# A change to a kernel

A Trainium2 kernel in raw Bass. Each change is traced through the code before it is run; then its result is given, and at the end why.

## The inputs

From the reference program:

~~~python
D_MODEL = 1024
BATCH = 1
SEQ = 2048
DEPTH = 1
CHUNK = 64
MIX_WIDTH = D_MODEL
ATTN_WIDTH = MIX_WIDTH // 2
HEAD_DIM = 64
N_Q_HEADS = ATTN_WIDTH // HEAD_DIM
N_KV_HEADS = 2
GQA_GROUP = N_Q_HEADS // N_KV_HEADS
WINDOW = 128
WINDOW_CHUNKS = WINDOW // CHUNK
ROPE_DIM = HEAD_DIM // 4
ROPE_THETA = 500000.0
HGRN_WIDTH = MIX_WIDTH - ATTN_WIDTH
HGRN_EXPAND = 128
HGRN_HEADS = HGRN_WIDTH // HGRN_EXPAND
HGRN_DK = HGRN_EXPAND
HGRN_DV = HGRN_WIDTH // HGRN_HEADS
D_FF = -(-8 * D_MODEL // (3 * 256)) * 256
RMS_EPS = 1e-6
NEG_INF = -1e30
Q_A = N_Q_HEADS * HEAD_DIM
KV_A = N_KV_HEADS * HEAD_DIM
IN_WIDTH = Q_A + 2 * KV_A + 4 * HGRN_WIDTH
SPLIT_POINTS = (Q_A, Q_A + KV_A, Q_A + 2 * KV_A, Q_A + 2 * KV_A + HGRN_WIDTH, Q_A + 2 * KV_A + 2 * HGRN_WIDTH, Q_A + 2 * KV_A + 3 * HGRN_WIDTH)
kernel_name = 'hymba_swa_sink_hgrn2_block'
_drawn_inputs = setup_inputs
def setup_inputs(seed: int = 0) -> dict:
    key = jax.random.key(seed)
    ks = jax.random.split(key, 12)
    def nrm(k, shape, scale):
        return jax.random.normal(k, shape, jnp.float32) * scale
    return {
        'x': nrm(ks[0], (BATCH, SEQ, D_MODEL), 1.0),
        'w_in': nrm(ks[1], (DEPTH, D_MODEL, IN_WIDTH), D_MODEL ** -0.5),
        'w_out': nrm(ks[2], (DEPTH, MIX_WIDTH, D_MODEL), MIX_WIDTH ** -0.5),
        'norm1_w': 1.0 + nrm(ks[3], (DEPTH, D_MODEL), 0.02),
        'norm2_w': 1.0 + nrm(ks[4], (DEPTH, D_MODEL), 0.02),
        'q_norm_w': 1.0 + nrm(ks[5], (DEPTH, HEAD_DIM), 0.02),
        'k_norm_w': 1.0 + nrm(ks[6], (DEPTH, HEAD_DIM), 0.02),
        'attn_sinks': nrm(ks[7], (DEPTH, N_Q_HEADS), 0.5),
        'hgrn_lb_logits': nrm(ks[8], (DEPTH + 1, HGRN_WIDTH), 0.5),
        'hgrn_gnorm_w': 1.0 + nrm(ks[9], (DEPTH, HGRN_DV), 0.02),
        'w_gate_up': nrm(ks[10], (DEPTH, D_MODEL, 2 * D_FF), D_MODEL ** -0.5),
        'w_down': nrm(ks[11], (DEPTH, D_FF, D_MODEL), D_FF ** -0.5),
    }
def setup_inputs(seed=0):
    import zlib
    import numpy as np
    out = dict(_drawn_inputs(seed))
    spreads = {}
    factors = {'norm1_w': 4.594,
     'norm2_w': 12.67,
     'q_norm_w': 8.0,
     'k_norm_w': 8.0,
     'attn_sinks': 8.0,
     'hgrn_gnorm_w': 5.866}
    for name, (base, spread) in spreads.items():
        noise = np.random.default_rng([zlib.crc32(name.encode()), seed]).standard_normal(out[name].shape)
        drawn = base * np.exp(spread * noise) if base else spread * noise
        out[name] = __import__('jax').numpy.asarray(drawn.astype(out[name].dtype))
    for name, factor in factors.items():
        out[name] = (out[name] * factor).astype(out[name].dtype)
    return out
~~~

## The kernel

This version passes the check below. Parts that the changes do not touch are left out, as marked.

~~~python
from contextlib import ExitStack
import numpy as np
import concourse.bass as bass
from concourse import mybir
F32 = mybir.dt.float32
F32R = mybir.dt.float32r
BF16 = mybir.dt.bfloat16
U32 = mybir.dt.uint32
ALU = mybir.AluOpType
ACT = mybir.ActivationFunctionType
AX = mybir.AxisListType
P = 128
SEQ, D = 2048, 1024
KT = D // P
CHUNK = 64
HD = 64
N_Q, N_KV = 8, 2
SLOTS = N_Q + N_KV
ROPE = HD // 4
HG = 4
D_FF = 2816
FT = D_FF // P
EPS = 1e-6
NEG = -1e30
TB = 512
NB = SEQ // TB
TT = TB // P
NC = TB // CHUNK
WC = 256
TH = 1024
HT = TH // P
CHUNKS = [("KV", 512, 256), ("QA0", 0, 256), ("QA1", 256, 256), ("F0", 1280, 128), ("F1", 1408, 128),
          ("Q01", 768, 256), ("I01", 1792, 256), ("G01", 2304, 256), ("F23", 1536, 256), ("Q23", 1024, 256),
          ("I23", 2048, 256), ("G23", 2560, 256)]
NW = len(CHUNKS) + D // WC
FIRST_HEAD = {"F0": 0, "F1": 1, "F23": 2, "Q01": 0, "Q23": 2}
HALF_CHUNKS = [n for n, c in enumerate(CHUNKS) if c[2] < WC]
WHOLE_CHUNKS = [n for n in range(NW) if n not in HALF_CHUNKS]
def chunk_name(n):
    return CHUNKS[n][0] if n < len(CHUNKS) else f"WO{n - len(CHUNKS)}"
def chunk_groups(n):
    name = chunk_name(n)
    return CHUNKS[n][2] // P if name in FIRST_HEAD else TT
GROUPS_TO = [sum(chunk_groups(m) for m in range(n)) for n in range(NW + 1)]
N_GROUPS = GROUPS_TO[NW]
CHUNK_AT = {chunk_name(n): n for n in range(NW)}
def block_steps():
    at = {}
    def after(name, group, *steps):
        at.setdefault((name, group), []).extend(steps)
# ... lines 51 to 110 left out
STEPS = block_steps()
def of_next_block(step):
    return step[0] in ("sq", "n1a", "n1b", "xT") or step[0] in ("split_hi", "split_lo") and step[1] == NW
def left_out(step, b):
    return of_next_block(step) if b == NB - 1 else step[0] == "mix"
LAST_YT_AT = 3
TR_KINDS = ("qT", "pt", "kt", "ds", "yt", "xT")
TR_USES = [s for s in STEPS if s[0] in TR_KINDS]
assert len(TR_USES) % 2 == 0
class Signal:
    def __init__(self, nc, ctx, name, per_pass, ahead=0):
        self.sem = ctx.enter_context(nc.semaphore(name))
        self.per_pass, self.ahead = per_pass, ahead
    def upto(self, n_pass, k):
        return n_pass * self.per_pass + (k + self.ahead)
class Places:
    def __init__(self, nc, at=0):
        self.nc, self.at = nc, at or (nc.sbuf_base + 63) // 64 * 64
    def put(self, name, shape, dt, at=None):
        size = int(np.prod(shape[1:])) * (2 if dt == BF16 else 4)
        offset = self.at if at is None else at
        if at is None:
            self.at += (size + 31) // 32 * 32
            assert self.at <= self.nc.sbuf_usable_end, (name, self.at)
        return self.nc.alloc_sbuf_tensor_at(name, list(shape), dt, offset=offset)
class Kept:
    def __init__(self, nc, ctx):
# ... lines 138 to 140 left out
        self.w_stage, self.stage_at = [], []
# ... lines 142 to 148 left out
        self.gu_loaded, self.first_hx_loaded = ctx.enter_context(nc.semaphore("gu_loaded0")), ctx.enter_context(nc.semaphore("first_hx_loaded"))
# ... lines 150 to 163 left out
def store_mixed(eng, hc, half, p, x, t, mixed, before, stored):
    to = hc[half].rearrange("b r q c -> r q b c")[:, p]
    eng.wait_ge(mixed, before + 1)
    eng.dma_start(to[:, 0:2], x[:, 0, :].rearrange("r (b c) -> r b c", b=2)).then_inc(stored, 16)
    eng.wait_ge(mixed, before + 2)
    eng.dma_start(to[:, 2:4], x[:, 1, :].rearrange("r (b c) -> r b c", b=2)).then_inc(stored, 16)
    eng.wait_ge(mixed, before + 3)
    eng.dma_start(to[:, 4:7], t[:]).then_inc(stored, 16)
def three_passes(pe, out, stationary, moving, tiles=range(KT), before=None, adds=False, ends=KT - 1):
    for k in tiles:
        if before is not None:
            before(k)
        pe.matmul(out, stationary[0](k), moving[0](k), start=(k == 0 and not adds), stop=False, skip_group_check=adds)
        pe.matmul(out, stationary[0](k), moving[1](k), start=False, stop=False, skip_group_check=adds)
        last = pe.matmul(out, stationary[1](k), moving[0](k), start=False, stop=(k == ends), skip_group_check=adds)
    return last
def build_phase_a(nc, ctx, dram, x_mid, hc, kept):
    def sem(name):
        return ctx.enter_context(nc.semaphore(name))
    def signal(name, per_pass, ahead=0):
        return Signal(nc, ctx, name, per_pass, ahead)
    ident, mid_ms = kept.ident, kept.mid_ms
    mem = Places(nc, kept.end)
    put = mem.put
# ... lines 188 to 261 left out
    def bank(name):
        return ctx.enter_context(nc.psum_tensor(name, [P, 512], F32))
# ... lines 264 to 338 left out
        kind = chunk_name(n)[:2] if chunk_name(n)[:2] in ("KV", "QA", "WO") else chunk_name(n)[0]
# ... lines 340 to 347 left out
        def load(n):
            m = n % NW
            if m in HALF_CHUNKS:
                sp.dma_start(w_stage[n % 2][:, :, 0:P], dram["w_half"][HALF_CHUNKS.index(m)]).then_inc(w_loaded[n % 2], 16)
            else:
                sp.dma_start(w_stage[n % 2][:, :, :], dram["w_whole"][WHOLE_CHUNKS.index(m)]).then_inc(w_loaded[n % 2], 16)
        first = dram["x_pad"][0].rearrange("(t p) d -> p t d", p=P)
# ... lines 355 to 361 left out
        def load_mix(p):
            if p > 0:
                sp.wait_ge(hc_stored, 48 * p)
            sp.dma_start(mix_x[:], mid_pairs[0, p]).then_inc(mix_in, 16)
# ... lines 366 to 388 left out
        def wait(sem, value):
            pool.wait_ge(sem, value)
            pool.sem_inc(pool_waited, 1)
        def load_rope(b):
            pool.dma_start(rope[:], dram["rope"][b:b + 1].rearrange("o p t c -> p (o t) c")).then_inc(rope_loaded, 16)
        def load_block(b):
            pool.dma_start(x_in[:], dram["x_pad"][b:b + 1].rearrange("o (t p) d -> p (o t) d", p=P)).then_inc(x_loaded, 16)
            load_rope(b)
# ... lines 397 to 406 left out
        def power(out, in_, width, ready, done, value, shape=None):
            pool.drain()
            pool.wait_ge(ready.sem, value)
            pool.tensor_tensor(out, in_, neg_half[:, 0:width], ALU.pow).then_inc(done.sem, 1)
# ... lines 411 to 417 left out
            def load_res(c, b=b):
                pool.dma_start(x_res[c % 2][:], x_cols[b:b + 1, :, :, c, :].rearrange("o p t n -> p (o t) n")).then_inc(xr_loaded[c % 2], 16)
            def store_res(c, b=b):
                wait(mid_squared.sem, mid_squared.upto(b, TT * (c + 1)))
                pool.dma_start(mid_cols[b:b + 1, :, :, c, :].rearrange("o p t n -> p (o t) n"), x_res[c % 2][:]).then_inc(xr_stored[c % 2], 16)
# ... lines 423 to 464 left out
        def split(b, n):
            s = n % 2
            loaded = b * (16 * NW // 2) + 16 * ((n + 1) // 2 + (1 - s))
            act.wait_ge(w_loaded[s], loaded)
            if n >= 1:
                act.wait_ge(pj_full.sem, pj_full.upto(b, GROUPS_TO[max(n - 1, 0)]))
            cols = P if n % NW in HALF_CHUNKS else WC
            act.activation(w_hi[s][:, :, 0:cols], w_stage[s][:, :, 0:cols], ACT.Copy).then_inc(w_hi_ready.sem, 1)
        def square_x(b, t):
            act.drain()
            if t == 0:
                act.wait_ge(x_loaded, b * 16 + 16)
            last = act.activation(junk[:], x_in[:, t, :], ACT.Square, accum_out=ss[:, t:t + 1])
            if t == TT - 1:
                last.then_inc(ss_ready.sem, 1)
        def evacuate_x(b, k, use, bank):
            act.wait_ge(tr_full.sem, tr_full.upto(b, use + 1))
            act.activation(hT_hi[:, k, :], bank[:], ACT.Copy, scale=n1w[:, k:k + 1]).then_inc(h_hi_ready.sem, 1)
# ... lines 483 to 495 left out
            def use_exp_table():
                if table[0] != "exp":
                    act.preload_act_table_set("natural_log_exp_and_others")
                table[0] = "exp"
# ... lines 500 to 611 left out
        def transpose_x(b, k, use, bank):
            if k == 0:
                pe.wait_ge(xn_ready.sem, xn_ready.upto(b, 1))
            for t in range(TT):
                last = pe.transpose(bank[:, t * P:(t + 1) * P], x_in[:, t, k * P:(k + 1) * P], ident[:])
            last.then_inc(tr_full.sem, 1)
        def bank_read(b, use):
            if use >= 2:
                read, index = tr_read[TR_USES[use - 2][0]]
                pe.wait_ge(read.sem, read.upto(b, index(TR_USES[use - 2])))
        def transpose_y(b, h, use):
            pe.wait_ge(y_nat_ready.sem, y_nat_ready.upto(b, h + 1))
            bank_read(b, use)
            for t in range(TT):
                last = pe.transpose(tr[use % 2][:, t * P:(t + 1) * P], y_nat[:, t, :], ident[:])
            last.then_inc(tr_full.sem, 1)
# ... lines 628 to 775 left out
    def _(dve):
        def split(b, n):
            s = n % 2
            cols = P if n % NW in HALF_CHUNKS else WC
            dve.wait_ge(w_hi_ready.sem, w_hi_ready.upto(b, n))
            dve.tensor_tensor(w_lo[s][:, :, 0:cols], w_stage[s][:, :, 0:cols], w_hi[s][:, :, 0:cols].bitcast(F32), ALU.subtract).then_inc(w_lo_ready.sem, 1)
        def mean_square_x(b):
            dve.wait_ge(ss_ready.sem, ss_ready.upto(b, 1))
            dve.tensor_scalar(ss[:], ss[:], 1.0 / D, EPS, ALU.mult, ALU.add).then_inc(ms_ready.sem, 1)
        def scale_x(b, t):
            if t == 0:
                dve.wait_ge(x_rs_ready.sem, x_rs_ready.upto(b, 1))
            last = dve.tensor_scalar(x_in[:, t, :], x_in[:, t, :], x_rs[:, t:t + 1], None, ALU.mult)
            if t == TT - 1:
                last.then_inc(xn_ready.sem, 1)
        def low_part(out, ps, weight, hi, ready):
            dve.scalar_tensor_tensor(out=out, in0=ps, scalar=weight, in1=hi.bitcast(F32), op0=ALU.mult, op1=ALU.subtract).then_inc(ready.sem, 1)
        def evacuate_x(b, k, bank):
            dve.wait_ge(h_hi_ready.sem, h_hi_ready.upto(b, k + 1))
            low_part(hT_lo[:, k, :], bank[:], n1w[:, k:k + 1], hT_hi[:, k, :], hT_ready)
# ... lines 796 to 822 left out
        for b in range(NB):
            use = 0
            for step in STEPS:
# ... lines 826 to 830 left out
                elif kind == "proj" and chunk_name(step[1])[:2] == "WO":
# ... lines 832 to 835 left out
                    dve.wait_ge(pj_full.sem, pj_full.upto(b, GROUPS_TO[n] + g + 1))
                    dve.tensor_tensor(x_res[c % 2][:, g, :], x_res[c % 2][:, g, :], pj[(GROUPS_TO[n] + g) % 2][:, 0:WC], ALU.add).then_inc(res_done.sem, 1)
                elif kind == "qn1":
                    t = step[1]
                    dve.wait_ge(q_sq_ready.sem, q_sq_ready.upto(b, t + 1))
                    dve.tensor_reduce(q_ss[:, t, :], qk_sq[:], AX.X, ALU.add)
                    dve.drain()
                    dve.tensor_scalar(q_ss[:, t, :], q_ss[:, t, :], 1.0 / HD, EPS, ALU.mult, ALU.add).then_inc(q_ms_ready.sem, 1)
                elif kind == "qn2":
                    t = step[1]
# ... lines 846 to 862 left out
                    dve.drain()
                    dve.tensor_tensor(q[:, :, 0:ROPE], rope_u[:], rope_v[:], ALU.add).then_inc(qk_ready.sem, 1)
                elif kind == "ha":
                    h = step[1]
                    dve.wait_ge(f_ready.sem, f_ready.upto(b, h + 1))
                    dve.tensor_scalar(f_gate[h][:], f_gate[h][:], one_less_lb[:, h:h + 1], lb[:, h:h + 1], ALU.mult, ALU.add).then_inc(fg_ready.sem, 1)
                elif kind == "hb":
                    h, s = step[1], step[1] % 2
# ... lines 871 to 879 left out
                    dve.tensor_tensor(k_end[s][:].rearrange("p (c s) -> p c s", s=CHUNK),
                                      chunks[:, :, CHUNK - 1:CHUNK].broadcast_to([P, NC, CHUNK]), chunks, ALU.subtract).then_inc(b_ready.sem, 1)
                elif kind == "hc":
                    h, s = step[1], step[1] % 2
# ... lines 884 to 889 left out
                elif kind == "sm1":
# ... lines 891 to 900 left out
                    dve.tensor_scalar(neg_top[:, s, :], top[:, s, :], -1.0, None, ALU.mult)
                    dve.tensor_tensor(sink_less[:, s, :], sink[:, kv, :], top[:, s, :], ALU.subtract).then_inc(sink_less_ready.sem, 1)
                elif kind == "sm2":
                    u, s = step[1], step[1] % 2
# ... lines 905 to 908 left out
                    dve.drain()
                    dve.tensor_tensor(prob[s][:], prob[s][:], denom[:, s, :, None].broadcast_to([P, 4, P]), ALU.mult).then_inc(prob_ready.sem, 1)
                elif kind == "pv":
                    t = step[1]
                    dve.wait_ge(yA_hi_ready.sem, yA_hi_ready.upto(b, t + 1))
                    split_cols = "p j (c q) -> p j c q"
                    dve.tensor_tensor(yA_lo[:, :, t * P:(t + 1) * P].rearrange(split_cols, c=2),
                                      pvb[:].rearrange("p (c j q) -> p j c q", c=2, j=4),
                                      yA_hi[:, :, t * P:(t + 1) * P].rearrange(split_cols, c=2).bitcast(F32), ALU.subtract).then_inc(yA_ready.sem, 1)
                elif kind == "att":
                    h = step[1]
# ... lines 920 to 932 left out
                elif kind == "on1":
                    h = step[1]
                    dve.wait_ge(o_sq_ready.sem, o_sq_ready.upto(b, h + 1))
                    dve.tensor_scalar(o_ss[:], o_ss[:], 1.0 / P, EPS, ALU.mult, ALU.add).then_inc(o_ms_ready.sem, 1)
                elif kind == "on2":
                    h = step[1]
                    dve.wait_ge(o_rs_ready.sem, o_rs_ready.upto(b, h + 1))
                    dve.tensor_tensor(y_nat[:], hb[:].rearrange("p (t c) -> p t c", c=P), o_rs[:, :, None].broadcast_to([P, TT, P]), ALU.mult).then_inc(hb_read.sem, 1)
                elif kind == "on3":
                    h = step[1]
# ... lines 943 to 967 left out
            dve.drain()
            dve.tensor_scalar(mid_ms[:, b * TT:(b + 1) * TT], mid_sum[:], 1.0 / D, EPS, ALU.mult, ALU.add).then_inc(mid_ready.sem, 1)
PRODUCTS = ("P1", "P6", "P5", "P2", "P7", "P3", "P4")
RIGHT = ("B11", "T2", "T1", "B21", "T3", "B22", "T4")
HC = ("B11", "B21", "T3", "B22", "T1", "T2", "T4")
LEFT = {"P1": (1, 0), "P6": (1, 1), "P5": (1, 2), "P2": (2, 0), "P7": (2, 2), "P3": (2, 3), "P4": (2, 1)}
BANK = {"P1": "A", "P6": "B", "P5": "C", "P2": "A", "P7": "B", "P3": "C", "P4": "D"}
ADDS = ("P2", "P7", "P3")
UNITS = 2 * FT
NP = len(PRODUCTS)
PAIRS = 4
K2 = KT // 2
TURNS = {(0, i): (0, i + 2) for i in range(5)}
TURNS.update({(FT - 1, i): (1, i - 1) for i in range(1, 7)})
TURNS[(FT, 0)] = (1, 6)
MIX_AT = (4, 7, 10, 13)
PAIRS_FF = FT // 2
TILES = 8
STAGES = ("P1", "P6", "P7", "P2", "P5", "P3", "P4")
A_SUMS = ("A11", "S2", "S3", "A12", "S1", "S4", "A22")
W_BLOCKS = ("B22", "B12", "B11", "B21")
W_SPAN = {"P1": (2, 1), "P6": (0, 3), "P7": (0, 2), "P2": (3, 1), "P5": (1, 2), "P3": (0, 1), "P4": (0, 4)}
ADDS_ON = ("P6", "P7", "P3")
INTO = {"P1": ("C11",), "P6": ("C12",), "P7": ("C21", "C22"), "P2": ("C11",), "P5": ("C22",), "P3": ("C12",), "P4": ("C21",)}
LAST_INTO = {"P2": "C11", "P5": "C22", "P3": "C12", "P4": "C21"}
FIRST_STAGES = 3
RES_SEMS = 4
STEPS_DOWN = TILES * len(STAGES)
def weight_batches():
    batches = []
    for s, name in enumerate(STAGES):
        n = max(4 // W_SPAN[name][1], 1)
        firsts = range(0, PAIRS_FF, n)
        for j, k in enumerate(firsts):
            at = None if s == 0 else TILES * (s - 1) + j * 6 // len(firsts)
            batches.append((s, k, min(n, PAIRS_FF - k), at))
    return batches
BATCHES = weight_batches()
FIRST_BATCHES = [b for b, batch in enumerate(BATCHES) if batch[3] is None]
def batches_at(step):
    return [b for b, batch in enumerate(BATCHES) if batch[3] == step]
def batch_of(s, k):
    return next(b for b, (stage, first, n, _) in enumerate(BATCHES) if stage == s and first <= k < first + n)
def first_into(step):
    return INTO[STAGES[step // TILES]] if step < TILES * FIRST_STAGES else ()
def residuals_to(step):
    return sum(len(first_into(n)) for n in range(step % RES_SEMS, step + 1, RES_SEMS))
def sums_before(step):
    return sum(len(INTO[STAGES[n // TILES]]) for n in range(step))
def done(unit, product):
    return NP * unit + PRODUCTS.index(product) + 1
class Ffn:
    def __init__(self, nc, ctx, dram, x_mid, hc, out, kept):
        self.dram = dram
        self.ident, self.mid_ms, self.rs = kept.ident, kept.mid_ms, kept.rs
        mem = Places(nc, kept.end)
        put = mem.put
# ... lines 1025 to 1035 left out
        mixed_w_at = mem.at
# ... lines 1037 to 1047 left out
        self.t_hi, self.t_lo = [], []
        for g in range(6):
            kept_k = 4 if g % 3 < 2 else PAIRS_FF - 8
            self.t_hi.append(put(f"b_t_hi{g}", [P, kept_k, 512], F32R, at=h_at[g]))
            self.t_lo.append(put(f"b_t_lo{g}", [P, kept_k, 512], F32R, at=h_at[g] + 8192))
        self.raw = [put(f"b_raw{i}", [P, 4, 512], F32, at=kept.stage_at[i]) for i in range(2)]
        sum_size = PAIRS_FF * P * 4
        self.s_hi, self.s_lo = [], []
        for i, at in enumerate((mixed_w_at, w1_at)):
            self.s_hi.append(put(f"b_s_hi{i}", [P, PAIRS_FF, P], F32R, at=at))
            self.s_lo.append(put(f"b_s_lo{i}", [P, PAIRS_FF, P], F32R, at=at + sum_size))
        self.s_stage = [put(f"b_s_stage{i}", [P, PAIRS_FF, P], F32, at=at) for i, at in enumerate((mixed_w_at + 24576 - sum_size, mixed_w_at + 2 * sum_size))]
        spare = [h_at[2] + 6144, h_at[2] + 8192 + 6144, h_at[5] + 6144, h_at[5] + 8192 + 6144]
        homes = {"C11": [h_at[6] + 2048 * g for g in range(TILES)], "C12": [w2_at + 2048 * g for g in range(TILES)],
                 "C22": [tail_at + 2048 * g for g in range(TILES)],
                 "C21": spare + [tail_at + 2048 * (TILES + g) for g in range(4)]}
        self.c = {name: [put(f"b_{name}_{g}", [P, 512], F32, at=at) for g, at in enumerate(homes[name])] for name in homes}
        self.hx_bank = [ctx.enter_context(nc.psum_tensor(f"b_hx_bank{s}", [P, D], F32)) for s in range(2)]
        self.bank = {name: ctx.enter_context(nc.psum_tensor(f"b_bank_{name}", [P, 512], F32)) for name in "ABCD"}
        self.down = [self.hx_bank[i // 2][:, (i % 2) * 512:(i % 2 + 1) * 512] for i in range(4)] + [self.bank[name][:] for name in "ABCD"]
        self.hc = hc
        self.s_dram = nc.dram_tensor("a_sums", [len(STAGES), 2, 4, P, PAIRS_FF, P], F32, kind="Internal").ap()
        self.mid_pairs = x_mid.rearrange("(h two q p) d -> h q p two d", h=2, two=2, q=PAIRS, p=P)
        self.mid_tiles = x_mid.rearrange("(h two t p) (n c) -> two n h t p c", h=2, two=2, t=4, p=P, n=2)
        self.out_tiles = out.rearrange("(h two t p) (n c) -> two n h t p c", h=2, two=2, t=4, p=P, n=2)
        def sem(name):
            return ctx.enter_context(nc.semaphore(name))
        self.n2w_in, self.first_hx_loaded = sem("b_n2w_in"), kept.first_hx_loaded
# ... lines 1076 to 1086 left out
        self.up_half_ready = sem("up_half_ready")
        self.silu_ready = [sem(f"silu_ready{i}") for i in range(2)]
        self.a_ready, self.sums_ready = sem("a_ready"), sem("sums_ready")
        self.a_stored = [[sem(f"a_stored{odd}{i}") for i in range(2)] for odd in range(2)]
        self.sum_stored = [sem(f"sum_stored{i}") for i in range(2)]
        self.t_loaded = [sem(f"t_loaded{i}") for i in range(2)]
        self.t_mixed, self.t_hi_ready, self.t_ready = sem("t_mixed"), sem("t_hi_ready"), sem("t_ready")
        self.s_loaded = [sem(f"s_loaded{i}") for i in range(2)]
        self.s_hi_ready, self.s_ready = sem("s_hi_ready"), sem("s_ready")
        self.step_done = sem("step_done")
        self.c_loaded = [sem(f"c_loaded{i}") for i in range(RES_SEMS)]
        self.c_added, self.y_stored = sem("c_added"), sem("y_stored")
def wait_from(eng, semaphore, value):
    if value > 0:
        eng.wait_ge(semaphore, value)
def build_ffn(nc, ctx, dram, x_mid, hc, out, kept):
# ... lines 1103 to 1105 left out
    def _(sp):
        def load_weights(unit):
            if unit >= 2:
                sp.wait_ge(f.w2_ready, 2 * (unit - 2) + 1)
            sp.dma_start(f.gu_stage[unit % 2][:], dram["w_gu"][unit % FT]).then_inc(f.gu_loaded[unit % 2], 16)
        def store(name, unit, tile, stored):
            to = f.s_dram[A_SUMS.index(name), unit // FT].rearrange("t p j c -> p t j c")[:, :, unit % FT // 2, :]
            sp.dma_start(to, tile[:].rearrange("p (t c) -> p t c", c=P)).then_inc(stored, 16)
        def store_a(unit):
            pair = unit // 2
            if unit % 2 == 0:
                sp.wait_ge(f.a_ready, 2 * unit + 1)
                store("A11", unit, f.a[0][0], f.a_stored[0][0])
                sp.wait_ge(f.sums_ready, 4 * pair + 1)
                store("S3", unit, f.gate[1], f.sum_stored[1])
            else:
                sp.wait_ge(f.a_ready, 2 * unit + 1)
                store("A12", unit, f.a[1][0], f.a_stored[1][0])
                sp.wait_ge(f.a_ready, 2 * unit + 2)
                store("A22", unit, f.a[1][1], f.a_stored[1][1])
                sp.wait_ge(f.sums_ready, 4 * pair + 2)
                store("S1", unit, f.a[0][1], f.a_stored[0][1])
                sp.wait_ge(f.sums_ready, 4 * pair + 3)
                store("S2", unit, f.gate[0], f.sum_stored[0])
                sp.wait_ge(f.sums_ready, 4 * pair + 4)
                store("S4", unit, f.gate[1], f.sum_stored[1])
        def load_sums(n):
            s, g = n // TILES, n % TILES
            if n == 0:
                sp.wait_ge(f.hx_full, 2 * 2 * NP)
            elif n == 1:
                sp.wait_ge(f.w2_ready, 2 * UNITS)
            else:
                sp.wait_ge(f.s_ready, n - 1)
            if s == 0 and g in (0, 4):
                sp.wait_ge(f.a_stored[0][0], 16 * PAIRS_FF * (g // 4 + 1))
            sp.dma_start(f.s_stage[n % 2][:], f.s_dram[s, g // 4, g % 4]).then_inc(f.s_loaded[n % 2], 16)
        def load_raw(b):
            s, k, n, _ = BATCHES[b]
            first, blocks = W_SPAN[STAGES[s]]
            if b == 0:
                sp.wait_ge(f.w2_ready, 2 * (UNITS - 1))
            elif b == 1:
                sp.wait_ge(f.hx_full, 2 * 2 * NP)
            else:
                sp.wait_ge(f.t_ready, b - 1)
            sp.dma_start(f.raw[b % 2][:, 0:n * blocks, :].rearrange("p (k b) c -> p k b c", b=blocks),
                         dram["w_dn"][k:k + n, :, first:first + blocks, :].rearrange("k p b c -> p k b c")).then_inc(f.t_loaded[b % 2], 16)
        def load_residual(n):
            for name in first_into(n):
                g = n % TILES
                sp.dma_start(f.c[name][g][:], f.mid_tiles[int(name[1]) - 1, int(name[2]) - 1, g // 4, g % 4]).then_inc(f.c_loaded[n % RES_SEMS], 16)
        load_weights(1)
        sp.dma_start(f.n2w[:], dram["n2w"]).then_inc(f.n2w_in, 16)
        for unit in range(UNITS):
            if unit + 2 < UNITS:
                load_weights(unit + 2)
            if unit == UNITS - 1:
                load_raw(0)
                load_raw(1)
                load_sums(0)
            if unit > 0:
                store_a(unit - 1)
        load_sums(1)
        load_raw(2)
        load_sums(2)
        load_raw(3)
        load_raw(4)
        sp.wait_ge(f.product_done, done(UNITS - 1, "P4"))
        for n in range(3):
            load_residual(n)
        store_a(UNITS - 1)
        for n in range(STEPS_DOWN):
# ... lines 1179 to 1188 left out
            if STAGES[n // TILES] in LAST_INTO:
                name, g = LAST_INTO[STAGES[n // TILES]], n % TILES
                sp.wait_ge(f.c_added, sums_before(n + 1))
                sp.dma_start(f.out_tiles[int(name[1]) - 1, int(name[2]) - 1, g // 4, g % 4], f.c[name][g][:]).then_inc(f.y_stored, 16)
        sp.wait_ge(f.y_stored, 16 * 4 * TILES)
    @blk.gpsimd
    def _(pool):
        def load_mix(p):
            if p == 0:
                pool.wait_ge(f.hx_full, 2 * NP)
            else:
                pool.wait_ge(f.hc_stored, 48 * p)
            pool.dma_start(f.mix_x[:], f.mid_pairs[1, p]).then_inc(f.mix_in, 16)
        def load_hx(half, q):
            if q >= 2:
                pool.wait_ge(f.hx_full, 2 * (NP * half + q - 1))
            pool.dma_start(f.hx[q % 2][:], f.hc[half, HC.index(RIGHT[q])]).then_inc(f.hx_loaded[q % 2], 16)
        for q in range(1, NP):
            load_hx(0, q)
# ... lines 1208 to 1218 left out
    def _(act):
        def w1_high(unit):
            act.wait_ge(f.gu_loaded[unit % 2], 16 * (unit // 2 + 1))
            if unit > 0:
                act.wait_ge(f.product_done, done(unit - 1, "P5"))
            act.activation(f.w1_hi[:, 0, :], f.gu_stage[unit % 2][:, 1, :], ACT.Copy).then_inc(f.w1_hi_ready, 1)
            act.wait_ge(f.mixed_w_ready, unit + 1)
            act.activation(f.w1_hi[:, 1:3, :], f.mixed_w[:, 0:2, :], ACT.Copy).then_inc(f.w1_hi_ready, 1)
        def w2_high(unit):
            if unit > 0:
                act.wait_ge(f.product_done, done(unit - 1, "P4"))
            act.activation(f.w2_hi[:, 0:2, :], f.gu_stage[unit % 2][:, 2:4, :], ACT.Copy).then_inc(f.w2_hi_ready, 1)
            act.activation(f.w2_hi[:, 2:4, :], f.mixed_w[:, 2:4, :], ACT.Copy).then_inc(f.w2_hi_ready, 1)
        def h_high(half, q):
            for part in range(2):
                at = 2 * (NP * half + q) + part
                act.wait_ge(f.hx_full, at + 1)
                if half and part == 0:
                    act.wait_ge(f.product_done, NP * (FT - 1) + q + 1)
                act.activation(f.h_hi[q][:, 2 * part:2 * part + 2, :], f.hx_bank[part][:].rearrange("p (k c) -> p k c", c=512), ACT.Copy).then_inc(f.h_hi_ready, 1)
        def turned(unit, i):
            if (unit, i) in TURNS:
                h_high(*TURNS[(unit, i)])
        def high_weights(b):
            s, k, n, _ = BATCHES[b]
            blocks = W_SPAN[STAGES[s]][1]
            if s == 0:
                act.wait_ge(f.product_done, done(UNITS - 1, ("P1", "P6", "P5")[k // 4]))
            elif s == 1:
                act.wait_ge(f.product_done, done(UNITS - 1, "P4"))
            else:
                act.wait_ge(f.step_done, TILES * (s - 1))
            if blocks == 1:
                act.wait_ge(f.t_loaded[b % 2], 16 * (b // 2 + 1))
            else:
                act.wait_ge(f.t_mixed, sum(W_SPAN[STAGES[BATCHES[i][0]]][1] > 1 for i in range(b + 1)))
            full = f.raw[b % 2][:, 0:n * blocks, :].rearrange("p (k b) c -> p k b c", b=blocks)[:, :, 0, :]
            act.activation(f.t_hi[3 * (s % 2) + k // 4][:, k % 4:k % 4 + n, :], full, ACT.Copy).then_inc(f.t_hi_ready, 1)
        def high_sums(n):
            if n == 0:
                act.wait_ge(f.w2_ready, 2 * UNITS)
            elif n == 1:
                act.wait_ge(f.product_done, done(UNITS - 1, "P5"))
            else:
                act.wait_ge(f.step_done, n - 1)
            act.wait_ge(f.s_loaded[n % 2], 16 * (n // 2 + 1))
            act.activation(f.s_hi[n % 2][:], f.s_stage[n % 2][:], ACT.Copy).then_inc(f.s_hi_ready, 1)
        w1_high(0)
        h_high(0, 0)
        w2_high(0)
        h_high(0, 1)
        for unit in range(UNITS):
            if unit > 0:
                w2_high(unit)
                turned(unit - 1, 6)
            act.wait_ge(f.product_done, done(unit, "P1"))
            wait_from(act, f.u3_ready, unit)
            act.activation(f.s1[:], f.bank["A"][:], ACT.Copy).then_inc(f.s1_ready, 1)
            turned(unit, 0)
            turned(unit, 1)
            if unit == UNITS - 1:
                high_weights(0)
                high_sums(0)
                high_weights(1)
            act.wait_ge(f.product_done, done(unit, "P5"))
            wait_from(act, f.up_half_ready, 2 * unit)
            act.activation(f.s5[:], f.bank["C"][:], ACT.Copy).then_inc(f.s5_ready, 1)
            turned(unit, 2)
            if unit + 1 < UNITS:
                w1_high(unit + 1)
            act.wait_ge(f.product_done, done(unit, "P2"))
            wait_from(act, f.a_ready, 2 * unit - 1)
            wait_from(act, f.sum_stored[0], 16 * (unit // 2))
# ... lines 1292 to 1307 left out
    def _(pe):
        def turn(half, q):
            for part in range(2):
                at = NP * half + q
                wait_from(pe, f.h_ready, 2 * (at - 1) + part + 1)
                if part == 0:
                    if at == 0:
# ... lines 1315 to 1352 left out
        def down(n):
# ... lines 1354 to 1357 left out
            if s > 0:
                pe.wait_ge(f.c_added, sums_before(n - TILES + 1))
            elif g == 4:
                pe.wait_ge(f.silu_ready[0], UNITS)
# ... lines 1362 to 1368 left out
            for k in range(PAIRS_FF):
                if g == 0:
                    pe.wait_ge(f.t_ready, batch_of(s, k) + 1)
                t_hi, t_lo = f.t_hi[x + k // 4][:, k % 4, :], f.t_lo[x + k // 4][:, k % 4, :]
                pe.matmul(out, s_hi[:, k, :], t_hi, start=(k == 0 and not adds), stop=False, skip_group_check=adds)
# ... lines 1374 to 1378 left out
        for unit in range(UNITS):
# ... lines 1380 to 1386 left out
    def _(dve):
        def low(out, full, hi, ready):
            dve.tensor_tensor(out, full, hi.bitcast(F32), ALU.subtract).then_inc(ready, 1)
        def mix(p):
            if p == 0:
                dve.wait_ge(f.rs_ready, 1)
                dve.wait_ge(f.n2w_in, 16)
            dve.wait_ge(f.mix_in, 16 * (p + 1))
            for part in range(2):
                mix_tokens(dve, f.mix_x, f.mix_t, f.rs, HT + p, f.n2w, f.mixed, part)
        def mix_weights(unit):
            w, s = f.gu_stage[unit % 2], f.mixed_w
            dve.wait_ge(f.gu_loaded[unit % 2], 16 * (unit // 2 + 1))
            wait_from(dve, f.w1_ready, 2 * unit)
            wait_from(dve, f.w2_ready, 2 * unit)
            dve.tensor_tensor(s[:, 1, :], w[:, 0, :], w[:, 3, :], ALU.add)
            dve.tensor_tensor(s[:, 2, :], w[:, 1, :], w[:, 0, :], ALU.subtract)
            dve.drain()
            dve.tensor_tensor(s[:, 0, :], s[:, 1, :], w[:, 1, :], ALU.subtract)
            dve.drain()
            dve.tensor_tensor(s[:, 3, :], w[:, 2, :], s[:, 0, :], ALU.subtract).then_inc(f.mixed_w_ready, 1)
        def w1_low(unit):
            dve.wait_ge(f.w1_hi_ready, 2 * unit + 1)
            low(f.w1_lo[:, 0, :], f.gu_stage[unit % 2][:, 1, :], f.w1_hi[:, 0, :], f.w1_ready)
            dve.wait_ge(f.w1_hi_ready, 2 * unit + 2)
            low(f.w1_lo[:, 1:3, :], f.mixed_w[:, 0:2, :], f.w1_hi[:, 1:3, :], f.w1_ready)
        def w2_low(unit):
            dve.wait_ge(f.w2_hi_ready, 2 * unit + 1)
            low(f.w2_lo[:, 0:2, :], f.gu_stage[unit % 2][:, 2:4, :], f.w2_hi[:, 0:2, :], f.w2_ready)
            dve.wait_ge(f.w2_hi_ready, 2 * unit + 2)
            low(f.w2_lo[:, 2:4, :], f.mixed_w[:, 2:4, :], f.w2_hi[:, 2:4, :], f.w2_ready)
        def h_low(half, q):
            for part in range(2):
                dve.wait_ge(f.h_hi_ready, 2 * (NP * half + q) + part + 1)
                low(f.h_lo[q][:, 2 * part:2 * part + 2, :], f.hx_bank[part][:].rearrange("p (k c) -> p k c", c=512), f.h_hi[q][:, 2 * part:2 * part + 2, :], f.h_ready)
        def turned(unit, i):
            if (unit, i) in TURNS:
                h_low(*TURNS[(unit, i)])
        def up_halves(unit):
            dve.wait_ge(f.u3_ready, unit + 1)
            a, stored = f.a[unit % 2], f.a_stored[unit % 2]
            dve.wait_ge(f.product_done, done(unit, "P4"))
            wait_from(dve, stored[0], 16 * (unit // 2))
            dve.tensor_tensor(a[0][:], f.u3[:], f.bank["D"][:], ALU.subtract).then_inc(f.up_half_ready, 1)
            dve.wait_ge(f.s5_ready, unit + 1)
            wait_from(dve, stored[1], 16 * (unit // 2))
            dve.tensor_tensor(a[1][:], f.u3[:], f.s5[:], ALU.add).then_inc(f.up_half_ready, 1)
        def a_products(unit):
            a = f.a[unit % 2]
            for i in range(2):
                dve.wait_ge(f.up_half_ready, 2 * unit + i + 1)
                dve.wait_ge(f.silu_ready[i], unit + 1)
                dve.tensor_tensor(a[i][:], a[i][:], f.gate[i][:], ALU.mult).then_inc(f.a_ready, 1)
        def a_sums(unit):
            even, odd = f.a
            dve.wait_ge(f.a_ready, 2 * unit + 2)
            if unit % 2 == 0:
                dve.tensor_tensor(f.gate[1][:], even[0][:], even[1][:], ALU.subtract).then_inc(f.sums_ready, 1)
            else:
                at = 4 * (unit // 2)
                dve.wait_ge(f.sums_ready, at + 1)
                dve.tensor_tensor(even[1][:], even[1][:], odd[1][:], ALU.add).then_inc(f.sums_ready, 1)
                dve.wait_ge(f.sums_ready, at + 2)
                dve.tensor_tensor(f.gate[0][:], even[1][:], even[0][:], ALU.subtract).then_inc(f.sums_ready, 1)
                dve.wait_ge(f.sums_ready, at + 3)
                dve.tensor_tensor(f.gate[1][:], odd[0][:], f.gate[0][:], ALU.subtract).then_inc(f.sums_ready, 1)
        def weights(b):
            s, k, n, _ = BATCHES[b]
            blocks = W_SPAN[STAGES[s]][1]
            parts = f.raw[b % 2][:, 0:n * blocks, :].rearrange("p (k b) c -> p k b c", b=blocks)
            full = parts[:, :, 0, :]
            if blocks > 1:
                dve.wait_ge(f.t_loaded[b % 2], 16 * (b // 2 + 1))
                for i in range(1, blocks):
                    if i > 1:
                        dve.drain()
                    last = dve.tensor_tensor(full, full, parts[:, :, i, :], (ALU.subtract, ALU.add, ALU.subtract)[i - 1])
                last.then_inc(f.t_mixed, 1)
            g, rows = 3 * (s % 2) + k // 4, slice(k % 4, k % 4 + n)
            dve.wait_ge(f.t_hi_ready, b + 1)
            low(f.t_lo[g][:, rows, :], full, f.t_hi[g][:, rows, :], f.t_ready)
        def low_sums(n):
            dve.wait_ge(f.s_hi_ready, n + 1)
            low(f.s_lo[n % 2][:], f.s_stage[n % 2][:], f.s_hi[n % 2][:], f.s_ready)
        def add_sums(n):
            s, g = n // TILES, n % TILES
            name = STAGES[s]
            dve.wait_ge(f.step_done, n + 1)
            if n < TILES * FIRST_STAGES:
                dve.wait_ge(f.c_loaded[n % RES_SEMS], 16 * residuals_to(n))
            for into in INTO[name]:
                c = f.c[into][g][:]
                dve.tensor_tensor(c, c, f.down[g], ALU.subtract if name == "P4" else ALU.add).then_inc(f.c_added, 1)
        mix_weights(0)
        w1_low(0)
# ... lines 1482 to 1484 left out
        for unit in range(UNITS):
# ... lines 1486 to 1492 left out
            dve.wait_ge(f.s1_ready, unit + 1)
            dve.wait_ge(f.product_done, done(unit, "P6"))
            wait_from(dve, f.silu_ready[1], unit)
            dve.tensor_tensor(f.u2[:], f.s1[:], f.bank["B"][:], ALU.add).then_inc(f.u2_ready, 1)
            turned(unit, 1)
            if unit > 0:
# ... lines 1499 to 1509 left out
            if unit in MIX_AT:
                mix(MIX_AT.index(unit))
            wait_from(dve, f.up_half_ready, 2 * unit)
            dve.wait_ge(f.product_done, done(unit, "P7"))
            dve.tensor_tensor(f.u3[:], f.s1[:], f.bank["B"][:], ALU.add).then_inc(f.u3_ready, 1)
            turned(unit, 4)
            dve.wait_ge(f.u2_ready, unit + 1)
            dve.wait_ge(f.product_done, done(unit, "P3"))
            dve.tensor_tensor(f.u2[:], f.u2[:], f.bank["C"][:], ALU.add).then_inc(f.late_gate_ready, 1)
            turned(unit, 5)
        weights(2)
        up_halves(UNITS - 1)
        a_products(UNITS - 1)
        a_sums(UNITS - 1)
        for n in range(STEPS_DOWN):
            if n + 1 < STEPS_DOWN:
                low_sums(n + 1)
# ... lines 1527 to 1529 left out
def build(nc, dram, out):
    x_mid = nc.dram_tensor("x_mid", [SEQ, D], F32, kind="Internal").ap()
    hc = nc.dram_tensor("hc", [2, len(HC), P, PAIRS, 512], F32, kind="Internal").ap()
    with ExitStack() as both:
        kept = Kept(nc, both)
        with ExitStack() as ctx:
            build_phase_a(nc, ctx, dram, x_mid, hc, kept)
        with ExitStack() as ctx:
            build_ffn(nc, ctx, dram, x_mid, hc, out, kept)
def rope_table():
    half = ROPE // 2
    inv = np.float32(500000.0) ** (-np.arange(half, dtype=np.float32) * np.float32(2.0) / np.float32(ROPE))
    angle = np.arange(SEQ, dtype=np.float32)[:, None] * inv[None, :].astype(np.float32)
    c, s = np.cos(angle).astype(np.float32), np.sin(angle).astype(np.float32)
    table = np.concatenate([c, c, -s, s], axis=1).reshape(NB, TT, P, 4 * half).transpose(0, 2, 1, 3)
    return np.ascontiguousarray(table)
def laid_out(x, w_in, w_out, norm1_w, norm2_w, q_norm_w, k_norm_w, attn_sinks, hgrn_lb_logits, hgrn_gnorm_w,
# ... lines 1547 to 1551 left out
    rows = np.concatenate([heads.transpose(1, 0, 2, 3).reshape(N_Q * HD, D), w_out[N_Q * HD:]])
# ... lines 1553 to 1558 left out
    return {
# ... lines 1560 to 1565 left out
        "qk_weight_T": np.tile(np.concatenate([np.ones((2, ROPE), np.float32), qk_weight[:, ROPE:]], axis=1).T, (2, 1)),
# ... lines 1567 to 1575 left out
def kernel(**inputs):
    import concourse.bacc as bacc
    from concourse.bass_utils import run_bass_kernel_spmd
    nc = bacc.Bacc("TRN2", target_bir_lowering=False, num_devices=1)
    arrays = {k: np.ascontiguousarray(a) for k, a in laid_out(**inputs).items()}
    dram = {k: nc.dram_tensor(k, a.shape, mybir.dt.from_np(a.dtype), kind="ExternalInput").ap() for k, a in arrays.items()}
    out = nc.dram_tensor("y", (SEQ, D), F32, kind="ExternalOutput").ap()
    build(nc, dram, out)
    r = run_bass_kernel_spmd(nc, [arrays], core_ids=[0])
    return r.results[0]["y"].reshape(1, SEQ, D)
~~~

## The check

Each version is built for the chip and then run in the instruction-level simulator with its race detector on. The run must end, and the outputs must be finite and agree with the reference within bounds. A version can fail by a data race, a semaphore race, a deadlock, NaN or inf, wrong values, a read of memory that it has not written, or a refusal by the build. The simulator fills memory that was never written with NaN and refuses most reads of bytes that still belong to an earlier tile. The race detector takes semaphore waits and drains, with what follows from them, as order. Queue order serves between TensorE's matmuls and transposes, except in the row-tile case below; on another engine it does not order a compute instruction's write after an earlier compute instruction's read, whatever the distance. It also counts as data races, when nothing orders them, two engines on one PSUM bank and 32-partition quadrant, reads included; two matmuls from different row tiles of one tiling mode into one bank and quadrant; and two Pool instructions in which different Q7 cores both read or both write the same 16 partitions, the cores being counted from each operand's start partition. A wait on an engine's compute instruction covers its earlier compute instructions. Most reads of SBUF or PSUM bytes last written under another tensor's name are refused, padding included.

## Change 1, to the kernel above

~~~diff
--- before.py
+++ after.py
@@ -986,7 +986,9 @@
 STAGES = ("P1", "P6", "P7", "P2", "P5", "P3", "P4")
 A_SUMS = ("A11", "S2", "S3", "A12", "S1", "S4", "A22")
 W_BLOCKS = ("B22", "B12", "B11", "B21")
-W_SPAN = {"P1": (2, 1), "P6": (0, 3), "P7": (0, 2), "P2": (3, 1), "P5": (1, 2), "P3": (0, 1), "P4": (0, 4)}
+W_SUMS = ("T1", "T2", "T3", "T4")
+RIGHT_OF = {"P1": "B11", "P6": "T2", "P7": "T3", "P2": "B21", "P5": "T1", "P3": "B22", "P4": "T4"}
+W_SUMS_AT = (23, 24) + tuple(range(25, 42, 2))
 ADDS_ON = ("P6", "P7", "P3")
 INTO = {"P1": ("C11",), "P6": ("C12",), "P7": ("C21", "C22"), "P2": ("C11",), "P5": ("C22",), "P3": ("C12",), "P4": ("C21",)}
 LAST_INTO = {"P2": "C11", "P5": "C22", "P3": "C12", "P4": "C21"}
@@ -995,15 +997,11 @@
 STEPS_DOWN = TILES * len(STAGES)
 def weight_batches():
     batches = []
-    for s, name in enumerate(STAGES):
-        n = max(4 // W_SPAN[name][1], 1)
-        firsts = range(0, PAIRS_FF, n)
-        for j, k in enumerate(firsts):
-            at = None if s == 0 else TILES * (s - 1) + j * 6 // len(firsts)
-            batches.append((s, k, min(n, PAIRS_FF - k), at))
+    for s in range(len(STAGES)):
+        for j, k in enumerate(range(0, PAIRS_FF, 4)):
+            batches.append((s, k, min(4, PAIRS_FF - k), TILES * (s - 1) + 2 * j if s else None))
     return batches
 BATCHES = weight_batches()
-FIRST_BATCHES = [b for b, batch in enumerate(BATCHES) if batch[3] is None]
 def batches_at(step):
     return [b for b, batch in enumerate(BATCHES) if batch[3] == step]
 def batch_of(s, k):
@@ -1051,6 +1049,8 @@
             self.t_hi.append(put(f"b_t_hi{g}", [P, kept_k, 512], F32R, at=h_at[g]))
             self.t_lo.append(put(f"b_t_lo{g}", [P, kept_k, 512], F32R, at=h_at[g] + 8192))
         self.raw = [put(f"b_raw{i}", [P, 4, 512], F32, at=kept.stage_at[i]) for i in range(2)]
+        self.w_blocks = put("b_w_blocks", [P, 4, 512], F32, at=kept.stage_at[1])
+        self.w_sums = put("b_w_sums", [P, 2, 512], F32, at=mixed_w_at + 16384)
         sum_size = PAIRS_FF * P * 4
         self.s_hi, self.s_lo = [], []
         for i, at in enumerate((mixed_w_at, w1_at)):
@@ -1066,6 +1066,7 @@
         self.bank = {name: ctx.enter_context(nc.psum_tensor(f"b_bank_{name}", [P, 512], F32)) for name in "ABCD"}
         self.down = [self.hx_bank[i // 2][:, (i % 2) * 512:(i % 2 + 1) * 512] for i in range(4)] + [self.bank[name][:] for name in "ABCD"]
         self.hc = hc
+        self.w_sums_dram = nc.dram_tensor("w_sums", [PAIRS_FF, P, 4, 512], F32, kind="Internal").ap()
         self.s_dram = nc.dram_tensor("a_sums", [len(STAGES), 2, 4, P, PAIRS_FF, P], F32, kind="Internal").ap()
         self.mid_pairs = x_mid.rearrange("(h two q p) d -> h q p two d", h=2, two=2, q=PAIRS, p=P)
         self.mid_tiles = x_mid.rearrange("(h two t p) (n c) -> two n h t p c", h=2, two=2, t=4, p=P, n=2)
@@ -1090,7 +1091,8 @@
         self.a_stored = [[sem(f"a_stored{odd}{i}") for i in range(2)] for odd in range(2)]
         self.sum_stored = [sem(f"sum_stored{i}") for i in range(2)]
         self.t_loaded = [sem(f"t_loaded{i}") for i in range(2)]
-        self.t_mixed, self.t_hi_ready, self.t_ready = sem("t_mixed"), sem("t_hi_ready"), sem("t_ready")
+        self.t_hi_ready, self.t_ready = sem("t_hi_ready"), sem("t_ready")
+        self.w_blocks_in, self.w_sums_ready, self.w_sums_stored = sem("w_blocks_in"), sem("w_sums_ready"), sem("w_sums_stored")
         self.s_loaded = [sem(f"s_loaded{i}") for i in range(2)]
         self.s_hi_ready, self.s_ready = sem("s_hi_ready"), sem("s_ready")
         self.step_done = sem("step_done")
@@ -1142,15 +1144,28 @@
             sp.dma_start(f.s_stage[n % 2][:], f.s_dram[s, g // 4, g % 4]).then_inc(f.s_loaded[n % 2], 16)
         def load_raw(b):
             s, k, n, _ = BATCHES[b]
-            first, blocks = W_SPAN[STAGES[s]]
             if b == 0:
                 sp.wait_ge(f.w2_ready, 2 * (UNITS - 1))
             elif b == 1:
+                sp.wait_ge(f.w_sums_stored, 48 * PAIRS_FF)
+            else:
+                sp.wait_ge(f.t_ready, b - 1)
+            name = RIGHT_OF[STAGES[s]]
+            blocks = dram["w_dn"][:, :, W_BLOCKS.index(name), :] if name in W_BLOCKS else f.w_sums_dram[:, :, W_SUMS.index(name), :]
+            sp.dma_start(f.raw[b % 2][:, 0:n, :], blocks[k:k + n].rearrange("k p c -> p k c")).then_inc(f.t_loaded[b % 2], 16)
+        def load_blocks(k):
+            if k == 0:
                 sp.wait_ge(f.hx_full, 2 * 2 * NP)
             else:
-                sp.wait_ge(f.t_ready, b - 1)
-            sp.dma_start(f.raw[b % 2][:, 0:n * blocks, :].rearrange("p (k b) c -> p k b c", b=blocks),
-                         dram["w_dn"][k:k + n, :, first:first + blocks, :].rearrange("k p b c -> p k b c")).then_inc(f.t_loaded[b % 2], 16)
+                sp.wait_ge(f.w_sums_stored, 48 * k)
+            sp.dma_start(f.w_blocks[:], dram["w_dn"][k]).then_inc(f.w_blocks_in, 16)
+        def store_w_sums(k):
+            sp.wait_ge(f.w_sums_ready, 3 * k + 1)
+            sp.dma_start(f.w_sums_dram[k, :, 0:2], f.w_sums[:]).then_inc(f.w_sums_stored, 16)
+            sp.wait_ge(f.w_sums_ready, 3 * k + 2)
+            sp.dma_start(f.w_sums_dram[k, :, 2], f.w_blocks[:, 0, :]).then_inc(f.w_sums_stored, 16)
+            sp.wait_ge(f.w_sums_ready, 3 * k + 3)
+            sp.dma_start(f.w_sums_dram[k, :, 3], f.w_blocks[:, 3, :]).then_inc(f.w_sums_stored, 16)
         def load_residual(n):
             for name in first_into(n):
                 g = n % TILES
@@ -1166,6 +1181,13 @@
                 load_sums(0)
             if unit > 0:
                 store_a(unit - 1)
+            if unit + 1 == W_SUMS_AT[0]:
+                load_blocks(0)
+            if unit in W_SUMS_AT:
+                k = W_SUMS_AT.index(unit)
+                store_w_sums(k)
+                if k + 1 < PAIRS_FF:
+                    load_blocks(k + 1)
         load_sums(1)
         load_raw(2)
         load_sums(2)
@@ -1241,19 +1263,14 @@
                 h_high(*TURNS[(unit, i)])
         def high_weights(b):
             s, k, n, _ = BATCHES[b]
-            blocks = W_SPAN[STAGES[s]][1]
             if s == 0:
                 act.wait_ge(f.product_done, done(UNITS - 1, ("P1", "P6", "P5")[k // 4]))
             elif s == 1:
                 act.wait_ge(f.product_done, done(UNITS - 1, "P4"))
             else:
                 act.wait_ge(f.step_done, TILES * (s - 1))
-            if blocks == 1:
-                act.wait_ge(f.t_loaded[b % 2], 16 * (b // 2 + 1))
-            else:
-                act.wait_ge(f.t_mixed, sum(W_SPAN[STAGES[BATCHES[i][0]]][1] > 1 for i in range(b + 1)))
-            full = f.raw[b % 2][:, 0:n * blocks, :].rearrange("p (k b) c -> p k b c", b=blocks)[:, :, 0, :]
-            act.activation(f.t_hi[3 * (s % 2) + k // 4][:, k % 4:k % 4 + n, :], full, ACT.Copy).then_inc(f.t_hi_ready, 1)
+            act.wait_ge(f.t_loaded[b % 2], 16 * (b // 2 + 1))
+            act.activation(f.t_hi[3 * (s % 2) + k // 4][:], f.raw[b % 2][:, 0:n, :], ACT.Copy).then_inc(f.t_hi_ready, 1)
         def high_sums(n):
             if n == 0:
                 act.wait_ge(f.w2_ready, 2 * UNITS)
@@ -1452,19 +1469,20 @@
                 dve.tensor_tensor(f.gate[1][:], odd[0][:], f.gate[0][:], ALU.subtract).then_inc(f.sums_ready, 1)
         def weights(b):
             s, k, n, _ = BATCHES[b]
-            blocks = W_SPAN[STAGES[s]][1]
-            parts = f.raw[b % 2][:, 0:n * blocks, :].rearrange("p (k b) c -> p k b c", b=blocks)
-            full = parts[:, :, 0, :]
-            if blocks > 1:
-                dve.wait_ge(f.t_loaded[b % 2], 16 * (b // 2 + 1))
-                for i in range(1, blocks):
-                    if i > 1:
-                        dve.drain()
-                    last = dve.tensor_tensor(full, full, parts[:, :, i, :], (ALU.subtract, ALU.add, ALU.subtract)[i - 1])
-                last.then_inc(f.t_mixed, 1)
-            g, rows = 3 * (s % 2) + k // 4, slice(k % 4, k % 4 + n)
+            g = 3 * (s % 2) + k // 4
             dve.wait_ge(f.t_hi_ready, b + 1)
-            low(f.t_lo[g][:, rows, :], full, f.t_hi[g][:, rows, :], f.t_ready)
+            low(f.t_lo[g][:], f.raw[b % 2][:, 0:n, :], f.t_hi[g][:], f.t_ready)
+        def w_sums(k, part):
+            w, t = f.w_blocks, f.w_sums
+            if part == 0:
+                dve.wait_ge(f.w_blocks_in, 16 * (k + 1))
+                dve.tensor_tensor(t[:, 0, :], w[:, 1, :], w[:, 2, :], ALU.subtract)
+                dve.drain()
+                dve.tensor_tensor(t[:, 1, :], w[:, 0, :], t[:, 0, :], ALU.subtract).then_inc(f.w_sums_ready, 1)
+            else:
+                dve.wait_ge(f.w_sums_ready, 3 * k + 1)
+                dve.tensor_tensor(w[:, 0, :], w[:, 0, :], w[:, 1, :], ALU.subtract).then_inc(f.w_sums_ready, 1)
+                dve.tensor_tensor(w[:, 3, :], t[:, 1, :], w[:, 3, :], ALU.subtract).then_inc(f.w_sums_ready, 1)
         def low_sums(n):
             dve.wait_ge(f.s_hi_ready, n + 1)
             low(f.s_lo[n % 2][:], f.s_stage[n % 2][:], f.s_hi[n % 2][:], f.s_ready)
@@ -1513,10 +1531,14 @@
             dve.wait_ge(f.product_done, done(unit, "P7"))
             dve.tensor_tensor(f.u3[:], f.s1[:], f.bank["B"][:], ALU.add).then_inc(f.u3_ready, 1)
             turned(unit, 4)
+            if unit in W_SUMS_AT:
+                w_sums(W_SUMS_AT.index(unit), 0)
             dve.wait_ge(f.u2_ready, unit + 1)
             dve.wait_ge(f.product_done, done(unit, "P3"))
             dve.tensor_tensor(f.u2[:], f.u2[:], f.bank["C"][:], ALU.add).then_inc(f.late_gate_ready, 1)
             turned(unit, 5)
+            if unit in W_SUMS_AT:
+                w_sums(W_SUMS_AT.index(unit), 1)
         weights(2)
         up_halves(UNITS - 1)
         a_products(UNITS - 1)
~~~

### Trace

1. Hunks in order.
 - Constants: `W_SPAN` goes; `W_SUMS`, `RIGHT_OF` and `W_SUMS_AT` come.
 - `weight_batches` always steps by 4 k-rows; `FIRST_BATCHES` goes.
 - Ffn: `w_blocks` at `kept.stage_at[1]`, `w_sums` at `mixed_w_at + 16384`, DRAM `w_sums_dram`; semaphore `t_mixed` is replaced by `w_blocks_in`, `w_sums_ready`, `w_sums_stored`.
 - SP: `load_raw` takes one block per k; `load_blocks` and `store_w_sums` are new and enter the unit loop.
 - ACT: `high_weights` reads raw directly.
 - DVE: `weights` loses its sums; `w_sums(k, part)` runs in the unit loop.

2. Constants. UNITS = 44 and PAIRS_FF = 11. `W_SUMS_AT` is 23, 24, then 25, 27, ..., 41 (nine), so 11 entries, one per k. Batches per stage are k = 0, 4, 8 with n = 4, 4, 3. `t_hi[g]` has 4, 4 and 3 rows for g % 3 = 0, 1, 2, so the `[:]` operands match `raw[:, 0:n, :]` in shape. Stage s is handled at steps 8(s-1), +2, +4. `batch_of` finds each k.

3. Do the sums give the same blocks? `W_BLOCKS` order is B22, B12, B11, B21. Part 0: t0 = w1-w2 = B12-B11; t1 = w0-t0 = B22-B12+B11. Part 1: w0 = B22-B12; w3 = t1-B21. The old spans gave P6 = B22-B12+B11, P7 = B22-B12, P5 = B12-B11, P4 = B22-B12+B11-B21. `RIGHT_OF` names T2, T3, T1, T4 for them, and P1, P2, P3 keep B11, B21, B22. The stores put t0, t1 at DRAM 0:2, w0 at 2 and w3 at 3, matching `W_SUMS.index`. Only rounding of T2 and T4 changes, at fp32 level.

4. DVE hazards inside `w_sums`. The Trainium skill says the DVE's per-op flush does not make a same-engine read-after-write safe. t0 to t1 has `dve.drain()`. Part 1 reads t1 and overwrites w0, which part 0 read: `dve.wait_ge(f.w_sums_ready, 3 * k + 1)` orders both. The second part 1 op reads t1 and w3, disjoint from w0 and w1. At the next k, t0 is overwritten after `w_blocks_in` 16(k+1), which SP reached through `w_sums_ready` 3k and `w_sums_stored` 48k. All operands are fp32 in SBUF; the pairs begin on partition 0.

5. DMA hazards on `w_blocks` and `w_sums`. Each k issues three stores of 16, so 48 per k. `load_blocks(k+1)` waits 48(k+1), the full total of everything issued, so no partial count can satisfy it. k = 0: loads give `w_blocks_in` 16, ready reaches 3, stored 48. k = 5 (unit 31): 96, 18, 288. k = 10 (unit 41): 176, 33, 528. SP waits `w_sums_ready` 3k+3 before its last store, so DVE reads of blocks 1 and 2 are also ahead of the reload. The store of w0 waits 3k+2 and is not touched again in that k. Each `w_blocks_in` wait has only its own load outstanding. Closed.

6. Do the new tiles land on live bytes? `w_blocks` is 4*512*4 = 8192 bytes, exactly `raw[1]`. The former first writer of those bytes waited `hx_full` 28, and `load_blocks(0)` waits the same. The old load also stood behind `load_raw(0)`'s `w2_ready` 86 in SP order; would something else live there until then? `raw[0]` carries that wait explicitly, and `raw[1]` named only `hx_full`, which fits the hx tile there; the allocating lines (1037 to 1047, 138 to 148) are left out, so a remainder stays unseen.

7. `w_sums` spans offsets 16384 to 20480 from `mixed_w_at`. `s_stage[0]` is 24576-5632 = 18944 to 24576, formerly guarded by `hx_full` 28. `s_stage[1]` is 11264 to 16896, guarded by `w2_ready` 88. Three 8192-byte tiles (`mixed_w`, one `gu_stage`, one `hx`) would make 24576, with the third starting at 16384; that agrees with both guards, though those lines are left out. DVE's first write is behind `w_blocks_in` 16, hence behind `hx_full` 28. Mixing happens at units 4 to 13 and feeds those hx loads, so it is earlier too.

8. Overlap at the tail: `load_sums(0)` writes 18944 to 20480, inside `w_sums`. Does anything order it after the last store? At unit 43 SP runs `load_raw(0)`, `load_raw(1)`, `load_sums(0)`; `load_raw(1)` waits `48 * PAIRS_FF` = 528 first. That wait covers DVE's accesses as well, and `load_sums(1)` at 16384 to 16896. It also frees `w_blocks` for `raw[1]`. The names are rewritten before they are read: raw, s_stage, w_blocks and w_sums all have a write first.

9. DRAM `w_sums_dram`: first read is batch 3 (P6, T2) in `load_raw(3)`, after the 528 wait on the same sequencer. The DMA page of the Trainium skill says a dependent DMA needs the earlier one's full semaphore count; 528 is full. Slice `[:, :, i, :]` is [11, 128, 512], then `[k:k+n]` rearranges to [128, n, 512], equal to the raw slice.

10. Raw chain after the removed `t_mixed`. ACT waits `t_loaded[b % 2]` at 16*(b//2+1); batches 0, 2, 4 give 16, 32, 48, one DMA per buffer in flight since `load_raw(b)` waits `t_ready` b-1. DVE waits `t_hi_ready` b+1, which carries the load. DVE no longer alters raw, so ACT reads need nothing more. Reuse of t_hi for s >= 2 waits `step_done` 8(s-1), the end of stage s-2. The preloads 0 to 4 are three first batches plus two; the loop lines 1179 to 1188 and the DVE loop's end are left out, but the second stage now has the same 0, 2, 4 pattern as the single-block stages had.

11. Deadlock in the unit loop? SP iteration u: weights u+2 (needs `w2_ready` 2u+1), `store_a(u-1)`, then `store_w_sums(k)`, which needs DVE at the end of unit u. What does DVE need by then? Weights of u+1 came in iteration u-1; `up_halves(u-1)` needs stores of `store_a(u-2)` or before; ACT in even unit 24 needs `sum_stored[0]` 192, given by `store_a(23)` in iteration 24, ahead of `store_w_sums(1)`. Part 0 in unit u needs `load_blocks(k)`, issued at an earlier iteration: 22 for unit 23, 23 for 24, 39 for 41. `load_blocks(0)` at iteration 22 needs the turn of (1, 6), placed by `TURNS` at (22, 0), whose weights 22 to 24 are already issued. No cycle in the printed lines.

12. Removed names `FIRST_BATCHES`, `W_SPAN`, `t_mixed`: no printed line still uses them; left-out lines cannot be checked.

13. Weighing: no fault is found. The riskiest new access is `w_sums` under `s_stage[0]` and `w_blocks` under `raw[1]`; `sp.wait_ge(f.w_sums_stored, 48 * PAIRS_FF)` closes both at the end and `hx_full` 28 at the start. What remains is the unseen placement, where a failure would be a data race. The forecast is a pass.

Verdict before the run: it passes the check (chance of passing: 85 in 100).

### Result

The version passed the check. It also gave the right result on a Trainium2 chip.

## Why change 1 passed

A near version failed with a data race:

~~~text
RaceCondition: Single-core race (core 0)
READ(b_w_sums_10734) without proper synchronization with prior op WRITE(b_w_sums_10734) which is DVE instruction #1442, but this READ is only synchronized with DVE instructions through #1441.
Prior Instruction I-20476 : DVE TensorTensor out=[dt.float32@b_w_sums_10734_set+512:[[1024, 128], [1, 512]]] in=[dt.float32@b_w_blocks_10733_set:[[2048, 128], [1, 512]], dt.float32@b_w_sums_10734_set:[[1024, 128], [1, 512]]] op=AluOpType.subtract  update:S[w_sums_ready]++1
[cut]
~~~

From that version to this one:

~~~diff
--- before.py
+++ after.py
@@ -1481,4 +1481,5 @@
                 dve.tensor_tensor(t[:, 1, :], w[:, 0, :], t[:, 0, :], ALU.subtract).then_inc(f.w_sums_ready, 1)
             else:
+                dve.wait_ge(f.w_sums_ready, 3 * k + 1)
                 dve.tensor_tensor(w[:, 0, :], w[:, 0, :], w[:, 1, :], ALU.subtract).then_inc(f.w_sums_ready, 1)
                 dve.tensor_tensor(w[:, 3, :], t[:, 1, :], w[:, 3, :], ALU.subtract).then_inc(f.w_sums_ready, 1)
~~~

In `w_sums`, part 0 writes `t[:, 1, :]` as its last DVE instruction, and part 1 reads it on the same engine in `dve.tensor_tensor(w[:, 3, :], t[:, 1, :], w[:, 3, :], ALU.subtract)`. Part 1 also overwrites `w[:, 0, :]`, which part 0 reads. Queue order covers neither. The line that does is `dve.wait_ge(f.w_sums_ready, 3 * k + 1)`: before batch k the count is 3k, so only the increment on the `t[:, 1, :]` subtract can meet it.

The near version lacks exactly that wait. Its message names the prior op as the subtract that writes `b_w_sums_10734_set+512` with `update:S[w_sums_ready]++1`, and says the read is synchronized only through #1441, one short of #1442. The later reader is not printed; it is likely part 1's `w[:, 3, :]` subtract, the DVE reader of that half in part 1.

The waits between the parts, such as `product_done` for `P3`, concern other work and evidently did not cover #1442; the order through #1441 is likely that of the `dve.drain()` just before the `t[:, 1, :]` subtract. The rule comes from the message; the Trainium skill's VectorE page agrees that the DRAIN does not make a same-engine read-after-write safe. The page also says that one intervening DVE op removed the staleness it measured, and the `late_gate_ready` add stands between the parts, so harm on a chip is unclear; not run there.

The trace in hindsight. The forecast was right. Step 4 decided it: it names `dve.wait_ge(f.w_sums_ready, 3 * k + 1)` as ordering both the read of t1 and the overwrite of w0, and the near version confirms the read.

Recounted: `W_SUMS_AT` has 2 + 9 = 11 entries; stores total 48 * 11 = 528; `w_sums` spans 16384 to 20480 and `s_stage[0]` 18944 to 24576; unit 41 gives 176, 33 and 528. 

Steps 6 and 7 rested on placement lines left out, with a guess of three 8192-byte tiles; step 10 rested on the unseen down loop and step 12 on left-out uses of removed names. The pass settles those doubts for the simulator.

To carry over. When a computation is split into two parts on one VectorE queue and the second reads or overwrites what the first's last instruction touched, look for an explicit drain between them, or a wait on the increment of that instruction or of a later VectorE compute instruction, and check that the wait's value can be met by no earlier one.
